# A change to a kernel

A Trainium2 kernel in Tile. Each change is traced through the code before it is run; then its result is given, and at the end why.

## The inputs

From the reference program:

~~~python
D_MODEL = 1024
BATCH = 1
SEQ = 256
DEPTH = 4
CHUNK = 64
N_MIXERS = 3
N_RET = (DEPTH + 2) // 3
N_CONV = (DEPTH + 1) // 3
N_SB = DEPTH // 3
RET_HEADS = 4
RET_DK = D_MODEL // RET_HEADS
RET_DV = 2 * D_MODEL // RET_HEADS
ROPE_BASE = 10000.0
CONV_WIDTH = 31
SB_HEADS = 16
SB_DH = D_MODEL // SB_HEADS
SB_BLOCK = 128
D_FF = 4 * D_MODEL
EPS = 1e-6
kernel_name = "hybrid_ret_conv_stickbreak_trunk"
_drawn_inputs = setup_inputs
def setup_inputs(seed: int = 0) -> dict:
    key = jax.random.key(seed)
    ks = iter(jax.random.split(key, 32))
    f32 = jnp.float32
    def nrm(shape, scale):
        return jax.random.normal(next(ks), shape, f32) * scale
    def gain(shape):
        return 1.0 + 0.02 * jax.random.normal(next(ks), shape, f32)
    D = D_MODEL
    return {
        "x": jax.random.normal(next(ks), (BATCH, SEQ, D), f32),
        "norm_mix": gain((DEPTH, D)),
        "norm_ffn": gain((DEPTH, D)),
        "ret_w_in": nrm((N_RET, D, 6 * D), D ** -0.5),
        "ret_q_norm": gain((N_RET, RET_DK)),
        "ret_k_norm": gain((N_RET, RET_DK)),
        "ret_gn_w": gain((N_RET, 2 * D)),
        "ret_gn_b": nrm((N_RET, 2 * D), 0.01),
        "ret_w_out": nrm((N_RET, 2 * D, D), (2 * D) ** -0.5),
        "conv_pw1_w": nrm((N_CONV, D, 2 * D), D ** -0.5),
        "conv_pw1_b": nrm((N_CONV, 2 * D), 0.01),
        "conv_dw_w": nrm((N_CONV, CONV_WIDTH, D), CONV_WIDTH ** -0.5),
        "conv_dw_b": nrm((N_CONV, D), 0.01),
        "conv_ln_w": gain((N_CONV, D)),
        "conv_ln_b": nrm((N_CONV, D), 0.01),
        "conv_pw2_w": nrm((N_CONV, D, D), D ** -0.5),
        "conv_pw2_b": nrm((N_CONV, D), 0.01),
        "sb_w_in": nrm((N_SB, D, 3 * D), D ** -0.5),
        "sb_q_norm": gain((N_SB, SB_DH)),
        "sb_k_norm": gain((N_SB, SB_DH)),
        "sb_w_out": nrm((N_SB, D, D), D ** -0.5),
        "ffn_w1": nrm((DEPTH, D, D_FF), D ** -0.5),
        "ffn_w2": nrm((DEPTH, D_FF, D), D_FF ** -0.5),
        "final_norm": gain((D,)),
    }
def setup_inputs(seed=0):
    import zlib
    import numpy as np
    out = dict(_drawn_inputs(seed))
    spreads = {}
    factors = {'ret_q_norm': 3.941,
     'ret_k_norm': 3.81,
     'ret_gn_w': 3.886,
     'ret_gn_b': 7.832,
     'conv_pw1_b': 8.0,
     'conv_dw_b': 5.859,
     'conv_ln_w': 5.426,
     'conv_ln_b': 8.0,
     'conv_pw2_b': 7.444,
     'sb_q_norm': 28.374,
     'sb_k_norm': 27.884,
     'final_norm': 8.431}
    for name, (base, spread) in spreads.items():
        noise = np.random.default_rng([zlib.crc32(name.encode()), seed]).standard_normal(out[name].shape)
        drawn = base * np.exp(spread * noise) if base else spread * noise
        out[name] = __import__('jax').numpy.asarray(drawn.astype(out[name].dtype))
    for name, factor in factors.items():
        out[name] = (out[name] * factor).astype(out[name].dtype)
    return out
~~~

## The kernel

This version passes the check below. Parts that the changes do not touch are left out, as marked.

~~~python
import numpy as np
from contextlib import ExitStack
import concourse.bass as bass
import concourse.tile as tile
from concourse import mybir
from concourse._compat import with_exitstack
F32 = mybir.dt.float32
F32R = mybir.dt.float32r
I32 = mybir.dt.int32
AF = mybir.ActivationFunctionType
ALU = mybir.AluOpType
AX = mybir.AxisListType
P = 128
D = 1024
S = 256
DFF = 4096
DEPTH = 4
NM = 3
RH = 4
DK = 256
DV = 512
CH = 64
CW = 31
CW0 = 25
SH = 16
DH = 64
EPS = 1e-6
DST = 6
SB_ORDER = (
# ... lines 30 to 34 left out
PET = (2, 3, 4, 5, 6, 7)
DVT = (0, 1)
NG = 8
HW = S + NG - 1
SW = P + NG // 2 - 1
HL = S + CW
RAWW = 8 * HW
MANUAL = {mybir.EngineType.DVE, mybir.EngineType.PE, mybir.EngineType.Pool, mybir.EngineType.Activation}
NEG = -1e30
OUT_ORDER = [(kb, p) for g in (0, 2) for kb in range(4) for p in (g, g + 1)]
def _b_pair(name, l, c0, nkb):
    return [(name, l, "b", kb, c0) for kb in range(nkb)]
# ... lines 47 to 86 left out
PLAN = _plan()
NUNIT = len(PLAN)
UPC = 2
NCHUNK = NUNIT // UPC
# ... lines 91 to 101 left out
        o.reshape(P, nk, nc_)[...] = blk.reshape(nk, P, nc_).transpose(1, 0, 2)
    return out
def _param_cols():
    off, cols = 0, {}
    def add(key, n):
        nonlocal off
        cols[key] = off
        off += n
# ... lines 110 to 120 left out
    add("pw2b", 8)
    add("sq", 1)
    add("sk", 1)
    return cols, off
PCOL, NPCOL = _param_cols()
NP0 = 2 * DEPTH * 8
def _pack_params(inp):
    out = np.zeros((P, NPCOL), np.float32)
    def put(key, vec):
        v = vec.reshape(-1, P).T
        out[:, PCOL[key] : PCOL[key] + v.shape[1]] = v
    put("norm_mix", inp["norm_mix"])
    put("norm_ffn", inp["norm_ffn"])
# ... lines 134 to 151 left out
    put("pw2b", inp["conv_pw2_b"][0])
    out[:DH, PCOL["sq"]] = inp["sb_q_norm"][0]
    out[DH:, PCOL["sq"]] = inp["sb_q_norm"][0]
    out[:DH, PCOL["sk"]] = inp["sb_k_norm"][0]
    out[DH:, PCOL["sk"]] = inp["sb_k_norm"][0]
    return out
def _const_cols():
    off, cols = 0, {}
    for key, n in [
        ("id", P), ("neg", P), ("U", P), ("m1", P), ("sc", 4), ("o32", 32), ("id32", 32), ("sel", 4),
        ("cos", S), ("sin", S), ("D", RH * 384),
    ]:
        cols[key] = off
        off += n
    return cols, off
CCOL, NCCOL = _const_cols()
def _consts():
    out = np.zeros((P, NCCOL), np.float32)
    def put(key, a):
        out[:, CCOL[key] : CCOL[key] + a.shape[1]] = a
    r = np.arange(P)
    put("id", np.eye(P))
# ... lines 174 to 177 left out
    put("id32", np.tile(np.eye(32), (4, 1)))
    put("sel", (r[:, None] // 32 == np.arange(4)[None, :]) / 32)
    put("sc", np.tile(np.array([[1 / 1024, 1 / 512, 1 / 256, 1 / 128]]), (P, 1)))
# ... lines 181 to 187 left out
    same = key // CH == tok // CH
# ... lines 189 to 194 left out
def v3(ap, a, b):
    return ap.rearrange("p (a b) -> p a b", a=a, b=b)
class Trunk:
    def __init__(self, ctx, tc, xT, w, prm, cst, fin, gn, out):
        self.tc, self.nc = tc, tc.nc
        self.w_d, self.out_d, self.x_d, self.fin_d, self.gn_d = w, out, xT, fin, gn
        pool = lambda name, bufs, **k: ctx.enter_context(tc.tile_pool(name=name, bufs=bufs, **k))
# ... lines 202 to 217 left out
        self.prm0 = self.cp.tile([P, NP0], F32, name="prm0", tag="prm0")
        self.prm = self.cp.tile([P, NPCOL - NP0], F32, name="prm", tag="prm")
        self.cst = self.cp.tile([P, NCCOL], F32, name="cst", tag="cst")
        self.rawt = self.raw.tile([P, RAWW], F32, name="raw0", tag="raw")
        self.raw1 = self.raw.tile([P, RAWW], F32, name="raw1", tag="raw")
        self.ones = self.tmp().bitcast(mybir.dt.bfloat16)[:, :512]
        nc.gpsimd.memset(self.ones, 1.0)
        self.warm(11)
        self.x = []
        for p in range(4):
            t = self.cp.tile([P, 512], F32, name=f"x{p}", tag=f"x{p}")
            nc.sync.dma_start(t, xT[:, p * 512 : (p + 1) * 512])
            self.x.append(t)
            if p == 0:
                nc.sync.dma_start(self.prm0, prm[:, :NP0])
            s = slice((p % 2) * 1024, (p % 2 + 1) * 1024)
            nc.sync.dma_start((self.rawt, self.raw1)[p // 2][:, s], w[p // 2][:, s])
        n = CCOL["D"]
# ... lines 236 to 239 left out
    def warm(self, n):
        ps = self.mis()
        for _ in range(n):
            self.tc.keep_in_program_order(
                self.nc.tensor.matmul(ps, self.ones[:, :P], self.ones, start=True, stop=True, skip_group_check=True)
            )
    def nm(self, s):
        self.n += 1
        return f"{s}_{self.n}"
    def c(self, key, n, o=0):
        return self.cst[:, CCOL[key] + o : CCOL[key] + o + n]
    def p(self, key, o=0, n=1):
        a = PCOL[key] + o
        return self.prm0[:, a : a + n] if a < NP0 else self.prm[:, a - NP0 : a - NP0 + n]
    def sc(self, k):
        return self.c("sc", 1, {1024: 0, 512: 1, 256: 2, 128: 3}[k])
    def acc(self):
        return self.acc_p.tile([P, 512], F32, name=self.nm("acc"), tag="acc")
    def mis(self):
        return self.mis_p.tile([P, 512], F32, name=self.nm("mis"), tag="mis")
    def bigt(self, dt=F32):
        return self.big.tile([P, 512], dt, name=self.nm("big"), tag="big")
    def tmp(self, n=512, dt=F32):
        return self.t2.tile([P, 4 * SW], dt, name=self.nm("t2"), tag="t2")[:, :n]
    def col(self, n, tag):
        return self.colp.tile([P, n], F32, name=self.nm(tag), tag=tag)
    def unit(self, key):
        return self.unit_lo(self.unit_hi(key))
    def unit_hi(self, key):
# ... lines 269 to 271 left out
        if o == 0 and self.un:
            self.rawt = self.raw1
            if self.un > UPC:
                self.rawt = self.raw.tile([P, RAWW], F32, name=self.nm("raw"), tag="raw")
# ... lines 276 to 284 left out
        hi = self.wp.tile([P, 1024], F32R, name=self.nm("wh"), tag="wh")
        lo = self.wp.tile([P, 1024], F32R, name=self.nm("wl"), tag="wl")
        n = 512 if self.un < 2 * UPC else 1024
        cuts = [slice(i, i + n) for i in range(0, 1024, n)]
        for s in cuts:
            nc.scalar.copy(hi[:, s], src[:, s])
        self.un += 1
        return hi, lo, src, cuts
    def unit_lo(self, u):
        hi, lo, src, cuts = u
        for s in cuts:
            self.nc.vector.tensor_sub(lo[:, s], src[:, s], hi[:, s])
        return hi, lo
    def unit_raw(self, key, tag, eng=None):
        n = PLAN.index(key)
        o = n % UPC * 1024
        t = self.wp.tile([P, 1024], F32, name=self.nm(tag), tag=tag)
        (eng or self.nc.sync).dma_start(t, self.w_d[n // UPC][:, o : o + 1024])
        return t
    def table(self, name):
        self.tc.keep_in_program_order(self.nc.scalar.preload_act_table_set(name))
    def split(self, src, eng="act"):
        nc = self.nc
        o = self.bigt(F32R)
        (nc.scalar.copy if eng == "act" else nc.vector.tensor_copy)(o[:, :S], src)
        nc.vector.tensor_sub(o[:, S:], src, o[:, :S])
        return o
# ... lines 312 to 326 left out
    def colsum(self, dst, src, sc, start=True, stop=True):
        return self.nc.tensor.matmul(dst, src, sc, start=start, stop=stop, skip_group_check=True)
    def bcast(self, cols, tag, bufs=2, keep=False):
        nc = self.nc
        ps = self.mis()
        for t in range(2):
            mm = nc.tensor.matmul(
                ps[:, t * P : (t + 1) * P], cols[:, t : t + 1].to_broadcast([P, P]), self.id, start=True, stop=True
            )
            if keep:
                self.tc.keep_in_program_order(mm)
        b = self.bc.tile([P, S], F32, name=self.nm(tag), tag=tag, bufs=bufs)
        nc.scalar.copy(b, ps[:, :S])
        return b
    def bcast_1(self, c, out):
        nc = self.nc
        ps = self.mis()
        nc.tensor.matmul(ps[:, :P], c.to_broadcast([P, P]), self.id, start=True, stop=True)
        nc.scalar.copy(out, ps[:, :P])
    def b2(self, b):
        return b.unsqueeze(1).to_broadcast([P, 2, S])
    def norm_begin(self):
        self.z = [None] * 8
        self.sq = None
    def norm_pair(self, p, wkey, wo, sq=True):
        nc = self.nc
        x = self.x[p]
        if wkey is not None:
            for j in range(2):
                s = slice(j * S, (j + 1) * S)
                wc = self.p(wkey, wo + 2 * p + j)
                z = self.zp.tile([P, 512], F32R, name=self.nm("z"), tag=f"z{2 * p + j}")
                nc.scalar.activation(out=z[:, :S], in_=x[:, s], func=AF.Copy, scale=wc)
                nc.vector.scalar_tensor_tensor(
                    out=z[:, S:], in0=x[:, s], scalar=wc, in1=z[:, :S], op0=ALU.mult, op1=ALU.subtract
                )
                self.z[2 * p + j] = z
        if sq:
            self.norm_sq(p)
    def norm_sq(self, p):
        nc = self.nc
        q = self.tmp()
        nc.scalar.activation(out=q, in_=self.x[p], func=AF.Square)
        if self.sq is None:
            self.sq = q
        else:
            a = self.tmp()
            (nc.vector if p == 3 and self.quick else nc.gpsimd).tensor_add(a, self.sq, q)
            self.sq = a
    def norm_r(self, halves=True):
        nc = self.nc
        sq, n = self.sq, 2
        if halves:
            sq, n = sq[:, :S], 1
            nc.gpsimd.tensor_add(sq, sq, self.sq[:, S:])
        ps = self.mis()
        for t in range(2):
            for j in range(n):
                self.colsum(ps[:, t : t + 1], sq[:, j * S + t * P : j * S + (t + 1) * P], self.sc(1024), j == 0, j == n - 1)
        m = self.col(2, "rm")
        nc.vector.tensor_scalar(out=m, in0=ps[:, :2], scalar1=EPS, scalar2=None, op0=ALU.add)
# ... lines 388 to 390 left out
    def norm_rb(self):
        nc = self.nc
        sq = self.sq[:, :S]
        nc.gpsimd.tensor_add(sq, sq, self.sq[:, S:])
        ps = self.mis()
        nc.tensor.matmul(ps[:, :S], self.c("m1", P), sq, start=True, stop=True)
        b = self.bc.tile([P, S], F32, name=self.nm("rb"), tag="rb")
        nc.vector.tensor_scalar(out=b, in0=ps[:, :S], scalar1=-1.0 / D, scalar2=EPS, op0=ALU.mult, op1=ALU.add)
        nc.vector.reciprocal(out=b, in_=b)
        return b
    def zs(self, k):
        return self.z[k]
    def mm_b(self, ps, w, acts, k0, first, last, before=None):
        nc = self.nc
        wh, wl = v3(w[0], 4, 256), v3(w[1], 4, 256)
        for kk in range(4):
            if before is not None:
                before(kk)
            a = acts(k0 + kk)
            ah, al = a[:, :S], a[:, S:]
            for m in range(2):
                o = ps[:, m * S : (m + 1) * S]
                cs = slice(m * P, (m + 1) * P)
                st = first and kk == 0 and m == 0
                en = last and kk == 3
# ... lines 416 to 419 left out
    def mm_w(self, ps, w, acts, k0, first, last, keep=False, before=None):
        nc = self.nc
        wh, wl = v3(w[0], 4, 256), v3(w[1], 4, 256)
        kw = dict(skip_group_check=True)
        for kk in range(4):
            if before is not None:
                before(k0 + kk)
            a = acts(k0 + kk)
            for m in range(2):
                cs = slice(m * P, (m + 1) * P)
                mm = nc.tensor.matmul(ps[m][:, :S], wl[:, kk, cs], a[:, :S], start=first and kk == 0, stop=False, **kw)
                if keep:
# ... lines 432 to 435 left out
    def pair_b(self, name, l, c0, acts, nkb=2):
        ps = self.acc()
        for kb in range(nkb):
            w = self.unit((name, l, "b", kb, c0))
            self.mm_b(ps, w, acts, kb * 4, kb == 0, kb == nkb - 1)
        return ps
    def pair_w(self, name, l, c0, acts, nkb=2, **keep):
        nc = self.nc
        ps = [self.acc(), self.acc()]
        for kb in range(nkb):
            w = self.unit((name, l, "b", kb, c0))
            self.mm_w(ps, w, acts, kb * 4, kb == 0, kb == nkb - 1, **keep)
        return self.sum_w(ps)
# ... lines 449 to 451 left out
        def onto(a):
            t = self.tmp()
            nc.vector.tensor_mul(v3(t, 2, S), v3(a, 2, S), self.b2(rb))
            nc.vector.tensor_add(x, x, t)
# ... lines 456 to 464 left out
    def sum_w(self, ps):
        nc = self.nc
        o = self.tmp()
        for m in range(2):
            s = slice(m * S, (m + 1) * S)
            nc.scalar.copy(o[:, s], ps[m][:, S:])
            nc.vector.tensor_add(o[:, s], ps[m][:, :S], o[:, s])
        return o
    def pairs_qk(self, name, l, c0):
        nc = self.nc
        ps = [[self.acc(), self.acc()], [self.mis(), self.mis()]]
        kw = dict(skip_group_check=True)
        for kb in range(4):
            w = self.unit((name, l, "qk", kb, c0))
            wh, wl = v3(w[0], 2, 512), v3(w[1], 2, 512)
            for kk, e in ((0, 0), (0, 1), (1, 0), (1, 1)) if kb < 3 else ((0, 0), (1, 0), (0, 1), (1, 1)):
                k = kb * 2 + kk
                z = self.zs(k)
                for m in range(2):
                    cs = slice(e * 256 + m * P, e * 256 + (m + 1) * P)
                    o = ps[e][m]
                    nc.tensor.matmul(o, wh[:, kk, cs], z, start=k == 0, stop=False, **kw)
                    nc.tensor.matmul(o[:, :S], wl[:, kk, cs], z[:, :S], start=False, stop=k == 7, **kw)
        return [self.sum_w(ps[0]), self.sum_w(ps[1])]
    def res_pairs(self, name, l, acts, nkb, group, evac, before=None):
        for g in range(4 // group):
            ps = [self.acc() for _ in range(group)]
            for kb in range(nkb):
                if before is not None:
                    before(kb)
                for p in range(group):
                    w = self.unit((name, l, "b", kb, (g * group + p) * 256))
                    self.mm_b(ps[p], w, acts, kb * 4, kb == 0, kb == nkb - 1)
                    if kb == nkb - 1:
                        evac(g * group + p, ps[p])
    def ffn(self, i, nxt):
# ... lines 501 to 503 left out
        def act(ps):
            t = self.tmp()
            if last:
                nc.vector.scalar_tensor_tensor(
                    out=v3(t, 2, S), in0=v3(ps, 2, S), scalar=0.0, in1=self.b2(rb[0]), op0=ALU.max, op1=ALU.mult
                )
            else:
                nc.scalar.activation(out=t, in_=ps, func=AF.Relu)
            s = self.tmp()
            nc.scalar.activation(out=s, in_=t, func=AF.Square)
            h.extend((self.split(s[:, :S], "dve"), self.split(s[:, S:], "dve")))
        def factor(k):
            if k == (2 if last else 0):
                rb.append(self.bcast(self.r, "rb", keep=True) if last else self.norm_rb())
                for x in held:
                    act(x)
        held = []
        for p in range(16):
# ... lines 522 to 527 left out
            if last and p == 0:
                with self.tc.high_priority():
                    self.norm_r(False)
        acts = lambda k: h[k]
# ... lines 532 to 545 left out
    def final(self, i, acts):
        nc = self.nc
        kw = dict(skip_group_check=True)
        self.table("sqrt_and_others")
        gain = [self.bigt() for _ in range(2)]
        for c in range(2):
            nc.sync.dma_start(gain[c], self.fin_d[:, c * 512 : (c + 1) * 512])
        rows = []
        f = self.cp.tile([P, 24], F32, name="fin", tag="fin")
        for c in range(2):
# ... lines 556 to 565 left out
            for kb, kk, t in steps:
                if kb not in w:
                    w[kb] = self.unit(("ffn_w2", i, "a", kb, c * 512))
                wh, wl = v3(w[kb][0], 2, 512), v3(w[kb][1], 2, 512)
                a = acts(kb * 2 + kk)
                s, sl = slice(t * P, (t + 1) * P), slice(S + t * P, S + (t + 1) * P)
                for n, (l, r) in enumerate(((a[:, s], wh), (a[:, s], wl), (a[:, sl], wh))):
                    self.tc.keep_in_program_order(nc.tensor.matmul(
                        ps[t], l, r[:, kk], start=False, stop=kb * 2 + kk == 31 and n == 2, **kw
                    ))
            if c == 0:
                for t in range(2):
                    q, g, sm = self.tmp(), self.tmp(), f[:, t : t + 1]
                    nc.scalar.activation(out=q, in_=ps[t], func=AF.Square, accum_out=sm)
                    nc.vector.tensor_mul(g, ps[t], gain[c])
                    rows.append(g)
# ... lines 582 to 585 left out
        y = []
        with self.tc.manual_schedule(engines={mybir.EngineType.DVE, mybir.EngineType.Activation}):
            for t in range(2):
                q = self.tmp()
                sm, rt, mh, yt, u = (f[:, k + t : k + t + 1] for k in (6, 8, 10, 12, 14))
                nc.scalar.activation(out=q, in_=ps[t], func=AF.Square, accum_out=sm)
                nc.scalar.activation(out=rt, in_=sm, func=AF.Sqrt, scale=1 / D, bias=f[:, 2 + t : 3 + t])
                nc.vector.tensor_scalar(
                    out=mh, in0=sm, scalar1=-0.5 / D, scalar2=f[:, 4 + t : 5 + t], op0=ALU.mult, op1=ALU.add
# ... lines 595 to 599 left out
                nc.vector.scalar_tensor_tensor(out=g, in0=ps[t], scalar=yt, in1=gain[1], op0=ALU.mult, op1=ALU.mult)
                nc.scalar.activation(out=rows[t], in_=rows[t], func=AF.Copy, scale=yt)
                r = slice(t * P, (t + 1) * P)
                nc.sync.dma_start(self.out_d[r, 512:], g)
                (nc.scalar if t else nc.sync).dma_start(self.out_d[r, :512], rows[t])
    def retention(self, j, nxt):
# ... lines 606 to 611 left out
        for h in range(RH):
            for isk in range(2):
                if j == h == 0:
                    if not isk:
                        first = self.pairs_qk("ret_w_in", j, 0)
                    ps = first[isk]
                else:
                    ps = (self.pair_w if j else self.pair_b)("ret_w_in", j, isk * D + h * DK, self.zs)
                sq = self.tmp()
                nc.scalar.activation(out=sq, in_=ps, func=AF.Square)
                g = self.tmp()
                for e in range(2):
                    s = slice(e * S, (e + 1) * S)
                    nc.scalar.activation(
                        out=g[:, s], in_=ps[:, s], func=AF.Copy, scale=self.p(("rk" if isk else "rq", j), e)
                    )
                if not isk:
                    sst.append(self.bigt())
                nc.gpsimd.tensor_add(sst[h][:, isk * S : (isk + 1) * S], sq[:, :S], sq[:, S:])
                if j == h == isk == 0:
                    for p in range(4):
                        self.norm_sq(p)
                if (h, isk) == ((0, 0) if j else (2, 0)):
                    self.norm_r()
                    ssq = self.mis()
                mc, ms = self.tmp(), self.tmp()
                nc.vector.tensor_mul(v3(mc, 2, S), v3(g, 2, S), cosb)
                nc.vector.tensor_mul(v3(ms, 2, S), v3(g, 2, S), sinb)
                o = self.bigt()
                nc.vector.tensor_sub(o[:, :S], mc[:, :S], ms[:, S:])
                nc.vector.tensor_add(o[:, S:], ms[:, :S], mc[:, S:])
                (k if isk else q).append(o)
        sr, sm = self.mis(), self.tmp()
        for h in (3, 0, 1, 2):
# ... lines 646 to 648 left out
        nc.scalar.copy(sm, sr)
        for isk in range(2):
            for t in range(2):
                o = isk * S + t * P
                self.colsum(ssq[:, t * 8 + isk * 4 : t * 8 + isk * 4 + 4], sm[:, o : o + P], self.c("sel", 4))
        m = self.col(16, "qkm")
        for t in range(2):
# ... lines 656 to 671 left out
        v, A = [], []
        for h in range(RH):
# ... lines 674 to 678 left out
            for t in range(2):
                raw, sm = self.tmp(), self.col(1, "vs")
                nc.scalar.activation(out=raw, in_=pv[t], func=AF.Copy, accum_out=sm)
                mu = self.col(1, "vm")
                nc.vector.tensor_scalar(out=mu, in0=sm, scalar1=1.0 / DV, scalar2=None, op0=ALU.mult)
                nc.vector.tensor_scalar(out=raw, in0=raw, scalar1=mu[:, 0:1], scalar2=None, op0=ALU.subtract)
                vh, vl = self.bigt(F32R), self.bigt(F32R)
                nc.scalar.copy(vh, raw)
                nc.vector.tensor_sub(vl, raw, vh)
# ... lines 688 to 699 left out
            for t, (c0, c1) in enumerate(((0, S), (S, S + P))):
# ... lines 701 to 703 left out
                )
            a1 = self.bigt(F32R)
            nc.scalar.copy(a1[:, :P], a[1])
            nc.vector.tensor_sub(a1[:, P : 2 * P], a[1], a1[:, :P])
            A.append((self.split(a[0]), a1))
        y = []
        for h in range(RH):
# ... lines 711 to 713 left out
            for t in range(2):
                ah, al = a0[:, t * P : (t + 1) * P], a0[:, S + t * P : S + (t + 1) * P]
                nc.tensor.matmul(yb[t], ah, vh, start=True, stop=False, **kw)
                nc.tensor.matmul(yb[t], ah, vl, start=False, stop=False, **kw)
                nc.tensor.matmul(yb[t], al, vh, start=False, stop=not t, **kw)
            nc.tensor.matmul(yb[1], a1[:, :P], vh1, start=False, stop=False, **kw)
            nc.tensor.matmul(yb[1], a1[:, :P], vl1, start=False, stop=False, **kw)
            nc.tensor.matmul(yb[1], a1[:, P : 2 * P], vh1, start=False, stop=True, **kw)
            m, sm = self.col(2, "vm2"), self.col(2, "vsq")
            for t in range(2):
                sq = self.tmp()
                nc.scalar.activation(out=sq, in_=yb[t], func=AF.Square, accum_out=sm[:, t : t + 1])
            fh = v3(fq, 2, 4)[:, :, h]
            nc.vector.scalar_tensor_tensor(
# ... lines 728 to 731 left out
            G = self.col(2, "G")
            nc.vector.tensor_mul(G, rs, fh)
            gn = [self.bigt() for _ in range(2)]
            for n in range(2):
                o = ((j * RH + h) * 2 + n) * DV
                nc.sync.dma_start(gn[n], self.gn_d[:, o : o + DV])
            pg = [self.acc(), self.acc()]
            for kb in range(4):
                w = self.unit(("ret_w_in", j, "a", kb, 4 * D + h * DV))
                self.mm_a(pg, w, kb)
            pt = [self.mis(), self.mis()]
            for t in range(2):
                sg, u = self.bigt(), self.tmp()
                nc.scalar.activation(out=sg, in_=pg[t], func=AF.Silu, scale=self.r[:, t : t + 1])
                nc.vector.scalar_tensor_tensor(
                    out=u, in0=yb[t], scalar=G[:, t : t + 1], in1=gn[0], op0=ALU.mult, op1=ALU.mult
# ... lines 748 to 750 left out
                for d in range(4):
                    o = (d % 2) * S + t * P
                    nc.tensor.transpose(pt[d // 2][:, o : o + P], u[:, d * P : (d + 1) * P], self.id)
            y += [self.split(pt[d // 2][:, (d % 2) * S : (d % 2 + 1) * S]) for d in range(4)]
        evac = self.out_begin(nxt)
        ps = {}
# ... lines 757 to 764 left out
    def out_begin(self, nxt, bias=None):
        nc = self.nc
        self.norm_begin()
        def evac(p, ps):
            x = self.x[p]
            if bias is None:
                nc.vector.tensor_add(x, ps, x)
            else:
                for f in range(2):
                    s = slice(f * S, (f + 1) * S)
                    xs = x[:, s].rearrange("p (a e) -> p e a", e=2)
                    nc.vector.scalar_tensor_tensor(
                        out=xs, in0=v3(ps[:, s], 2, P), scalar=self.p(bias, 2 * p + f), in1=xs, op0=ALU.add, op1=ALU.add,
                    )
            self.norm_pair(p, *nxt)
        return evac
    def out_proj(self, name, l, y, nkb, group, nxt, bias=None, before=None):
        self.res_pairs(name, l, lambda k: y[k], nkb, group, self.out_begin(nxt, bias), before)
    def mm_a(self, ps, w, kb):
        nc = self.nc
        wh, wl = v3(w[0], 2, 512), v3(w[1], 2, 512)
        for kk in range(2):
            k = kb * 2 + kk
            z = self.zs(k)
            zh, zl = z[:, :S], z[:, S:]
            for t in range(2):
                s = slice(t * P, (t + 1) * P)
                nc.tensor.matmul(ps[t], zh[:, s], wh[:, kk], start=k == 0, stop=False, skip_group_check=True)
                nc.tensor.matmul(ps[t], zh[:, s], wl[:, kk], start=False, stop=False, skip_group_check=True)
                nc.tensor.matmul(ps[t], zl[:, s], wh[:, kk], start=False, stop=k == 7, skip_group_check=True)
    def conv(self, j, nxt):
# ... lines 796 to 801 left out
        v0, v1, v2 = (self.p("dwp", f * n, n) for f in range(3))
        nc.gpsimd.tensor_sub(v2, v1, v2)
        nc.gpsimd.tensor_sub(v1, v1, v0)
        for i, d in enumerate(PET):
            strip[d] = []
            for v in (v0, v1, v2):
                o = self.bigt()
                nc.gpsimd.tensor_mul(
                    v3(o, 16, 32), self.c("id32", 32).unsqueeze(1).to_broadcast([P, 16, 32]),
                    v[:, i * 16 : (i + 1) * 16].unsqueeze(2).to_broadcast([P, 16, 32]),
                )
                strip[d].append(o)
        def spread(d0, step):
            t = self.raw.tile([P, RAWW], F32, name=self.nm("raw"), tag="raw")
            for d in range(d0, d0 + 2, step):
                rows = self.dram.tile([step, 4, 32, HL], F32, name=self.nm("hd"), tag=f"hd{step}")
# ... lines 818 to 828 left out
        def gate_in(p, pg):
            u, sg = self.tmp(), self.tmp()
            nc.vector.tensor_mul(v3(u, 2, S), v3(pg, 2, S), self.b2(rb))
            for f in range(2):
                s = slice(f * S, (f + 1) * S)
                nc.scalar.activation(out=sg[:, s], in_=u[:, s], func=AF.Sigmoid, bias=self.p("pw1b", 8 + 2 * p + f))
            return sg
        def glu(p, pa, sg):
            va = self.tmp()
            nc.vector.tensor_mul(v3(va, 2, S), v3(pa, 2, S), self.b2(rb))
            for f in range(2):
                s = slice(f * S, (f + 1) * S)
                o = self.bigt()
                nc.gpsimd.memset(o[:, :CW], 0.0)
                nc.vector.scalar_tensor_tensor(
                    out=o[:, CW : CW + S], in0=va[:, s], scalar=self.p("pw1b", 2 * p + f), in1=sg[:, s],
                    op0=ALU.add, op1=ALU.mult,
                )
                hc.append(o)
        def pairsum(d):
            hs4[d] = self.tmp(4 * SW)
            e = v3(h4[d], 4, HW)[:, :, : 2 * SW].rearrange("p j (k e) -> p j k e", e=2)
            nc.gpsimd.tensor_add(v3(hs4[d], 4, SW), e[:, :, :, 0], e[:, :, :, 1])
        def hs(h, o=0):
            return slice(o + h * P, o + (h + 1) * P)
        tap = lambda t, w: hc[t][:, w + 1 : w + 1 + S]
        byhalf = lambda a: a.rearrange("p (a e) -> p e a", e=2)
        wc = lambda t, w: self.p("dww", DVT.index(t) * CW + w)
        db = lambda t: self.p("dwb", t)
        kw = dict(skip_group_check=True)
        cc = [self.bigt() for _ in range(8)]
        halves = lambda t, n: (t[:, :n], t[:, S : S + n])
        r0, r1 = halves(self.mis(), S), halves(self.bigt(), S)
        def tap_dve(t, w, a, first):
            if first:
                nc.vector.tensor_scalar(out=a, in0=tap(t, w), scalar1=wc(t, w), scalar2=None, op0=ALU.mult)
            else:
                nc.vector.scalar_tensor_tensor(out=a, in0=tap(t, w), scalar=wc(t, w), in1=a, op0=ALU.mult, op1=ALU.add)
        def tap_pool(t, w, a, first):
            pr = a if first else self.prp.tile([P, S], F32, name=self.nm("pr"), tag="pr")
            if w:
                nc.scalar.activation(out=pr, in_=tap(t, w), func=AF.Copy, scale=wc(t, w))
            else:
                nc.scalar.activation(out=pr, in_=tap(t, w), func=AF.Identity, scale=wc(t, w), bias=db(t))
            if not first:
                nc.gpsimd.tensor_add(a, a, pr)
        pw1 = [(c + p * 256, kb) for p in range(4) for c in (D, 0) for kb in range(2)]
        w = {}
        def fetch(n):
            if n < len(pw1):
                w[n] = self.unit(("conv_pw1_w", j, "b", pw1[n][1], pw1[n][0]))
        key = lambda kb, p: ("conv_pw2_w", j, "b", kb, p * 256)
        at = [0, 0]
        def taps(n, m):
            for k, (tap_, t, r, c) in enumerate(((tap_dve, 0, r0, n), (tap_pool, 1, r1, m))):
                for x in range(at[k], min((CW0, CW)[t], at[k] + c)):
                    tap_(t, x, r[x % 2], x < 2)
                at[k] += c
        def taps_0(a, b):
            for x in range(a, b):
                tap_pool(0, x, r1[0], x == CW0)
        with self.tc.manual_schedule(engines={mybir.EngineType.PE, mybir.EngineType.DVE}):
            for n in range(4):
                fetch(n)
# ... lines 893 to 920 left out
        def taps_pe(d, f, gs=range(NG // 2)):
            if (d, 0) not in pb:
                b = self.acc()
                for i in range(3):
# ... lines 925 to 937 left out
        L = {}
        lnb, lnr = (self.bc.tile([P, S], F32, name=self.nm(k), tag=k, bufs=1) for k in ("lnb", "lnr"))
        def square(d, *h):
            s = hs(h[0]) if h else slice(0, S)
            nc.scalar.activation(out=cc[d][:, S:][:, s], in_=cc[d][:, s], func=AF.Square)
        def stats(h, *ds):
            if ("st", h) not in L:
                L["st", h] = self.mis()
            for d in ds:
                o = 32 * (d % 4)
                nc.tensor.matmul(
                    L["st", h][o : o + 32, :S], self.c("o32", 32), v3(cc[d], 2, S)[:, :, hs(h)],
                    start=d < 4, stop=d >= 4, **kw,
                )
        def stats_out(h):
            L["sm", h] = self.tmp(S)
            nc.scalar.copy(L["sm", h], L["st", h][:, :S])
            L["sc", h] = self.mis()
        def cols(h):
            for e in range(2):
                self.colsum(L["sc", h][:, e : e + 1], L["sm", h][:, hs(e)], self.sc(128), e == 0, True)
        def mean_in(h):
            L["mc", h] = self.col(1, "lnc")
            nc.vector.tensor_copy(L["mc", h], L["sc", h][:, :1])
        def mean_out(h):
            self.bcast_1(L["mc", h], lnb[:, hs(h)])
        def scale_in(h):
            mc, m2, m = L["mc", h], self.col(1, "lnm2"), self.col(1, "lnm")
            nc.vector.tensor_mul(m2, mc, mc)
            nc.vector.scalar_tensor_tensor(
                out=m, in0=L["sc", h][:, 1:2], scalar=EPS, in1=m2, op0=ALU.add, op1=ALU.subtract
            )
            L["rs", h] = self.rsqrt(m, 1, "v")
        def scale_out(h):
            self.bcast_1(L["rs", h], lnr[:, hs(h)])
        def sum_1():
            nc.gpsimd.tensor_add(v3(cc[1][:, :S], 2, P), byhalf(r1[0]), byhalf(r1[1]))
        def shift_a():
            L["ps"] = self.mis()
            for t in range(2):
                self.colsum(L["ps"][:, t : t + 1], cc[1][:, t * P : (t + 1) * P], self.sc(128))
        def shift_b():
            L["s0"] = self.col(2, "lns")
            nc.vector.tensor_copy(L["s0"], L["ps"][:, :2])
        def shift_bb():
            L["s"] = self.bcast(L["s0"], "Gb")
        def shift_c():
            nc.gpsimd.tensor_sub(cc[1][:, :S], cc[1][:, :S], L["s"])
        def fin_0(a, b):
            c = v3(cc[0][:, :S], 2, P)
            nc.vector.scalar_tensor_tensor(
                out=c, in0=byhalf(a), scalar=db(0), in1=v3(L["s"], 2, P), op0=ALU.add, op1=ALU.subtract
            )
            nc.vector.tensor_add(c, c, byhalf(b))
        def fin_1():
            c = v3(cc[0][:, :S], 2, P)
            nc.vector.tensor_add(c, c, byhalf(r1[0]))
        def fin_a(d, f, h=None):
            t, src = slice(0, S) if h is None else hs(h), pb[d, f]
            n = 2 if h is None else 1
            nc.vector.scalar_tensor_tensor(
                out=v3(cc[d][:, t], n, P), in0=src.unsqueeze(1).to_broadcast([P, n, P]), scalar=db(d),
                in1=v3(L["s"][:, t], n, P), op0=ALU.add, op1=ALU.subtract,
            )
        def fin_b(d, f, h, sq=True):
            c = cc[d][:, hs(h)]
            nc.vector.tensor_add(c, c, pb[d, f])
            if sq:
                square(d, h)
        def swish_mean(t, *ds):
            for d in ds:
                c = cc[d][:, t]
                nc.vector.tensor_sub(c, c, lnb[:, t])
        def swish(t, *ds, fn=None):
            for d in ds:
                c = cc[d][:, t]
                nc.vector.tensor_mul(c, c, lnr[:, t])
                ak = dict(in_=c, func=AF.Silu, scale=self.p("lnw", d), bias=self.p("lnb", d))
                if fn is not None:
                    nc.scalar.activation(out=fn(d), **ak)
                nc.scalar.activation(out=c, **ak)
        y = {}
        def swish_hl(*ds):
            def hi(d):
                y[d] = self.bigt(F32R)
                return y[d][:, :S]
            a = slice(0, S)
            swish(a, ds[0], fn=hi)
            for d, e in zip(ds, ds[1:] + (None,)):
                if e is not None:
                    swish(a, e, fn=hi)
                nc.vector.tensor_sub(y[d][:, S:], cc[d][:, a], y[d][:, a])
        def mm_h(p, kks, h):
            for kk in kks:
                w = v3(W[p], 4, 256)
                for m in range(2):
                    nc.tensor.matmul(
                        ps[p][:, m * S : (m + 1) * S][:, hs(h)], w[:, kk, m * P : (m + 1) * P], cc[kk][:, hs(h)],
                        start=kk == m == h == 0, stop=False, **kw,
                    )
        with self.tc.manual_schedule(engines=MANUAL):
            glu(3, pa, sg)
            spread(6, 1)
            W = []
            def fetch_w():
                p = len(W)
                W.append(self.unit_raw(key(0, p), ("wh", "wl")[p % 2], nc.scalar))
# ... lines 1045 to 1054 left out
            pairsum(4)
            pairsum(5)
            taps_0(CW0, CW0 + 4)
            shift_bb()
            taps_0(CW0 + 4, CW)
            self.table("silu_and_others")
            taps(CW, 0)
            taps_pe(2, 2)
            shift_c()
            taps_pe(4, 1)
            for d in (2, 3):
                fin_a(d, 0)
                fin_b(d, 1, 0, d == 3)
                if d == 2:
                    fin_b(d, 2, 1, False)
                    square(d)
            taps_pe(5, 1)
            square(1)
            fin_0(*r0)
            taps_pe(4, 0)
            taps_pe(5, 0)
            for d in (4, 5):
                fin_a(d, 0)
                fin_b(d, 1, 0)
                if d == 4:
                    fin_1()
                    square(0)
            fetch_w()
            pairsum(6)
            taps_pe(6, 1)
            taps_pe(6, 0)
            fin_a(6, 0)
            fin_b(6, 1, 0)
            fetch_w()
            stats(0, 0, 1, 2, 3, 4, 5)
            pairsum(7)
            taps_pe(7, 1)
            taps_pe(7, 0)
            fin_a(7, 0, 0)
            fin_b(7, 1, 0)
            fin_a(7, 0, 1)
            taps_pe(3, 2)
            fin_b(3, 2, 1)
            fetch_w()
            taps_pe(4, 2, range(2))
            stats(0, 6, 7)
            stats_out(0)
            fetch_w()
            taps_pe(4, 2, range(2, 4))
            fin_b(4, 2, 1)
            cols(0)
            mean_in(0)
            scale_in(0)
            taps_pe(5, 2)
            mean_out(0)
            taps_pe(6, 2, range(2))
            swish_mean(hs(0), 0, 1, 2, 3)
            scale_out(0)
            taps_pe(6, 2, range(2, 4))
            swish(hs(0), 0, 1, 2, 3)
            taps_pe(7, 2)
            for d in (5, 6, 7):
                fin_b(d, 2, 1)
            stats(1, 0, 1, 2, 3, 4)
            ps = [self.acc() for _ in range(4)]
            mm_h(0, range(3), 0)
            stats(1, 5, 6, 7)
            stats_out(1)
            mm_h(0, range(3, 4), 0)
            mm_h(1, range(1), 0)
            cols(1)
            mean_in(1)
            mm_h(1, range(1, 2), 0)
            mm_h(1, range(2, 3), 0)
            mean_out(1)
            W1 = [self.unit_hi(key(1, p)) for p in range(2)]
            scale_in(1)
            swish_mean(hs(1), 0, 1, 2, 3)
            mm_h(1, range(3, 4), 0)
            mm_h(2, range(2), 0)
            scale_out(1)
            mm_h(2, range(2, 4), 0)
            mm_h(3, range(4), 0)
            swish(hs(1), 0, 1, 2, 3)
            W1 = [self.unit_lo(u) for u in W1]
            for p in range(4):
                mm_h(p, range(4), 1)
            swish_mean(slice(0, S), 4, 5, 6, 7)
            swish_hl(4, 5, 6, 7)
            W1 += [self.unit(key(1, p)) for p in (2, 3)]
        evac = self.out_begin(nxt, "pw2b")
        for p in range(4):
            self.mm_b(ps[p], W1[p], lambda k: y[k], 4, False, True)
            evac(p, ps[p])
    def stick(self, j, nxt):
        nc = self.nc
        self.table("natural_log_exp_and_others")
        kw = dict(skip_group_check=True)
        Ur, m1r, idr, negr = (self.cp.tile([P, P], F32R, name=f"{k}r", tag=f"{k}r") for k in ("U", "m1", "id", "neg"))
        for t, key in ((Ur, "U"), (m1r, "m1"), (idr, "id"), (negr, "neg")):
            nc.vector.tensor_copy(t, self.c(key, P))
        G = {}
        def proj(b, kb):
            if kb == 0:
                G["p", b] = self.acc(), self.acc()
            w = self.unit(("sb_w_in", j, "qk", kb, b * 256))
            self.mm_a(G["p", b], w, kb)
        def rnorm():
            self.norm_r(False)
            G["r64"], G["rr"] = self.col(2, "r64"), self.col(4, "rr")
            nc.vector.tensor_scalar(out=G["r64"], in0=self.r2, scalar1=1.0 / DH, scalar2=None, op0=ALU.mult)
            rr = v3(G["rr"], 2, 2)
            nc.vector.tensor_scalar(out=rr[:, :, 0], in0=self.r, scalar1=DH ** -0.5, scalar2=None, op0=ALU.mult)
            nc.vector.tensor_copy(rr[:, :, 1], self.r)
        def norm(b):
            pss = G["p", b]
            m = self.col(16, "qkm")
            for t in range(2):
                sq = self.tmp()
                nc.scalar.activation(out=sq, in_=pss[t], func=AF.Square)
                ss = self.col(8, f"sbs{t}")
                nc.vector.tensor_reduce(out=ss, in_=v3(sq, 8, DH), op=ALU.add, axis=AX.X)
                nc.vector.tensor_scalar(
                    out=m[:, t * 8 : t * 8 + 8], in0=ss, scalar1=G["r64"][:, t : t + 1], scalar2=EPS,
                    op0=ALU.mult, op1=ALU.add,
                )
            rs = self.rsqrt(m, 16, "qk")
            f = self.col(16, "sbf")
            nc.vector.tensor_mul(v3(f, 4, 4), v3(rs, 4, 4), G["rr"].unsqueeze(2).to_broadcast([P, 4, 4]))
            for t in range(2):
                sc = self.tmp()
                nc.vector.tensor_mul(
                    v3(sc, 8, DH), v3(pss[t], 8, DH), f[:, t * 8 : t * 8 + 8].unsqueeze(2).to_broadcast([P, 8, DH])
                )
                G["sc", b, t] = sc
        def trans(b, isk=1):
            pt = self.mis()
            for pr in range(2):
                for t in range(2):
                    nc.tensor.transpose(
                        pt[:, pr * S + t * P : pr * S + (t + 1) * P],
                        G["sc", b, t][:, isk * S + pr * P : isk * S + (pr + 1) * P], self.id,
                    )
            G["qk"[isk], b] = self.bigt()
            nc.scalar.activation(out=G["qk"[isk], b], in_=pt, func=AF.Copy, scale=self.p(("sq", "sk")[isk]))
            if not isk:
                G["f", b] = f = self.bigt()
                nc.gpsimd.memset(f, 0.0)
                for e in range(2):
                    r = slice(e * DH, (e + 1) * DH)
                    nc.scalar.activation(
                        out=v3(f[r, e * S : (e + 1) * S], 2, P), in_=v3(pt, 2, S)[r, :, P:], func=AF.Copy,
                        scale=self.p("sq")[r],
                    )
        def logits(b):
            z2, z0, z1 = self.mis(), self.mis(), self.mis()
            zb = G["z", b] = [z0, z1, z2]
            kT, qT = G["k", b], G["q", b]
            for e in range(2):
                for pr in range(2):
                    o = (2 * e + pr) * P
                    nc.tensor.matmul(
                        zb[2][:, o : o + P], kT[:, pr * S + P : (pr + 1) * S], G["f", b][:, o : o + P],
                        start=o == 0, stop=False, **kw,
                    )
            def mask(z):
                n = z.shape[1]
                nc.tensor.matmul(z, idr, negr.unsqueeze(1).to_broadcast([P, n, P]), start=False, stop=True, **kw)
            mask(v3(zb[2], 4, P))
            for pr in range(2):
                for e in range(2):
                    r = slice(e * DH, (e + 1) * DH)
                    nc.tensor.matmul(
                        zb[e][:, pr * S : (pr + 1) * S], kT[r, pr * S : pr * S + P], qT[r, pr * S : (pr + 1) * S],
                        start=pr == 0, stop=False, **kw,
                    )
            for e in range(2):
                mask(v3(zb[e], 2, S)[:, :, :P])
        def soft(b):
            zb = G["z", b]
            for i in (2, 0, 1):
                ab, ex, ln, l = self.tmp(), self.tmp(), self.tmp(), self.tmp()
                nc.scalar.activation(out=ab, in_=zb[i], func=AF.Abs)
                nc.scalar.activation(out=ex, in_=ab, func=AF.Exp, scale=-1.0)
                nc.scalar.activation(out=ln, in_=ex, func=AF.Ln, bias=1.0)
                nc.vector.scalar_tensor_tensor(out=l, in0=zb[i], scalar=0.0, in1=ln, op0=ALU.max, op1=ALU.add)
                lh, ll = self.bigt(F32R), self.bigt(F32R)
                nc.vector.tensor_copy(lh, l)
                nc.vector.tensor_sub(ll, l, lh)
                G["l", b, i] = lh, ll
        def weights(b, i):
            zb = G["z", b]
            for x in G["l", b, i]:
                nc.tensor.matmul(zb[i], Ur, x, start=False, stop=True, **kw)
            if i < 2:
                o = v3(zb[i], 2, S)[:, :, P:]
                for x in G["l", b, 2]:
                    nc.tensor.matmul(o, m1r, v3(x[:, i * S : (i + 1) * S], 2, P), start=False, stop=True, **kw)
            G["A", b, i] = self.bigt()
            nc.scalar.activation(out=G["A", b, i], in_=zb[i], func=AF.Exp)
        def values(cb, kb):
            if kb == 0:
                G["pv", cb] = self.acc(), self.acc()
            pv = G["pv", cb]
            w = self.unit(("sb_w_in", j, "a", kb, 2 * D + cb * 512))
            self.mm_a(pv, w, kb)
            if kb == 3:
                for t in range(2):
                    G["v", cb, t] = self.bigt()
                    nc.scalar.activation(out=G["v", cb, t], in_=pv[t], func=AF.Copy, scale=self.r[:, t : t + 1])
        def mix(b):
            A = [G["A", b, i] for i in range(3)]
            yb = self.mis()
            for h in range(4):
                pr, e = divmod(h, 2)
                hd = b * 4 + h
                vs = slice((hd % 8) * DH, (hd % 8 + 1) * DH)
                o = yb[e * DH : (e + 1) * DH, pr * S : (pr + 1) * S]
                nc.tensor.matmul(
                    o, G["v", hd // 8, 0][:, vs], A[e][:, pr * S : (pr + 1) * S], start=True, stop=False, **kw
                )
                nc.tensor.matmul(
                    o[:, P:], G["v", hd // 8, 1][:, vs], A[2][:, (2 * e + pr) * P : (2 * e + pr + 1) * P], start=False, stop=True, **kw
                )
            G["y"] += [self.split(yb[:, :S]), self.split(yb[:, S:])]
        G["y"] = []
        table = {
            "p": proj, "r": rnorm, "n": norm, "u": lambda b: trans(b, 0), "t": trans, "l": logits, "s": soft, "w": weights, "v": values, "m": mix
        }
        def go(steps):
            for step in steps.split():
                table[step[0]](*(int(c) for c in step[1:]))
        def between(kb):
            if kb == 1:
                go(SB_ORDER[1])
        with self.tc.manual_schedule(engines={mybir.EngineType.PE}):
            go(SB_ORDER[0])
            self.out_proj("sb_w_out", j, G["y"], 2, 4, nxt, before=between)
    def run(self):
        self.table("silu_and_others")
        self.quick = False
        self.norm_begin()
        for p in range(4):
            self.norm_pair(p, "norm_mix", 0, False)
        for i in range(DEPTH):
            kind, j = i % NM, i // NM
            self.quick = False
            (self.retention, self.conv, self.stick)[kind](j, ("norm_ffn", i * 8))
            self.quick = (i + 1) % NM == 1
            self.ffn(i, ("norm_mix", (i + 1) * 8) if i + 1 < DEPTH else None)
@with_exitstack
def trunk_kernel(ctx: ExitStack, tc: tile.TileContext, *args):
    Trunk(ctx, tc, *args).run()
def kernel(**inputs):
    import concourse.bacc as _bacc
    from concourse.bass_utils import run_bass_kernel_spmd as _run
    inp = {k: np.asarray(a) for k, a in inputs.items()}
    xT = np.ascontiguousarray(inp["x"][0].T.reshape(8, P, S).transpose(1, 0, 2).reshape(P, 8 * S))
    arrays = {
        "in_x": xT,
        "in_w": _pack_weights(inp),
        "in_prm": _pack_params(inp),
        "in_cst": _consts(),
        "in_fin": np.ascontiguousarray(np.broadcast_to(inp["final_norm"], (P, D))),
        "in_gn": np.ascontiguousarray(
            np.broadcast_to(
                np.stack([inp["ret_gn_w"].reshape(2, RH, DV), inp["ret_gn_b"].reshape(2, RH, DV)], 2).reshape(-1),
                (P, 4 * RH * DV),
            )
        ),
    }
    nc = _bacc.Bacc("TRN2", target_bir_lowering=False, num_devices=1)
    args = [
        nc.dram_tensor(n, a.shape, mybir.dt.from_np(a.dtype), kind="ExternalInput").ap() for n, a in arrays.items()
    ]
    args.append(nc.dram_tensor("out_0", (S, D), F32, kind="ExternalOutput").ap())
    with tile.TileContext(nc, schedule_with_timeline_sim=True) as tc:
        trunk_kernel(tc, *args)
    r = _run(nc, [arrays], core_ids=[0])
    o = r.results[0]["out_0"]
    return o.reshape(1, S, D)
~~~

## The check

Each version is built for the chip and then run in the instruction-level simulator with its race detector on. The run must end, and the outputs must be finite and agree with the reference within bounds. A version can fail by a data race, a semaphore race, a deadlock, NaN or inf, wrong values, a read of memory that it has not written, or a refusal by the build. The simulator fills memory that was never written with NaN and refuses most reads of bytes that still belong to an earlier tile. Tile gives a tile its slot at its first write; tiles of one tag take their slots in the order in which the code first writes them, while other ready work may be reordered; a deadlock over slots is found when the kernel is built. The race detector takes semaphore waits and drains, with what follows from them, as order. Queue order serves between TensorE's matmuls and transposes, except in the row-tile case below; on another engine it does not order a compute instruction's write after an earlier compute instruction's read, whatever the distance. It also counts as data races, when nothing orders them, two engines on one PSUM bank and 32-partition quadrant, reads included; two matmuls from different row tiles of one tiling mode into one bank and quadrant; and two Pool instructions in which different Q7 cores both read or both write the same 16 partitions, the cores being counted from each operand's start partition. A wait on an engine's compute instruction covers its earlier compute instructions. Most reads of SBUF or PSUM bytes last written under another tensor's name are refused, padding included.

## Change 1, to the kernel above

~~~diff
--- before.py
+++ after.py
@@ -1210,26 +1210,26 @@
             z2, z0, z1 = self.mis(), self.mis(), self.mis()
             zb = G["z", b] = [z0, z1, z2]
             kT, qT = G["k", b], G["q", b]
+            def mask(z):
+                n = z.shape[1]
+                nc.tensor.matmul(z, idr, negr.unsqueeze(1).to_broadcast([P, n, P]), start=True, stop=False, **kw)
+            mask(v3(z2, 4, P))
+            for e in range(2):
+                mask(v3(zb[e], 2, S)[:, :, :P])
             for e in range(2):
                 for pr in range(2):
                     o = (2 * e + pr) * P
                     nc.tensor.matmul(
                         zb[2][:, o : o + P], kT[:, pr * S + P : (pr + 1) * S], G["f", b][:, o : o + P],
-                        start=o == 0, stop=False, **kw,
+                        start=False, stop=False, **kw,
                     )
-            def mask(z):
-                n = z.shape[1]
-                nc.tensor.matmul(z, idr, negr.unsqueeze(1).to_broadcast([P, n, P]), start=False, stop=True, **kw)
-            mask(v3(zb[2], 4, P))
             for pr in range(2):
                 for e in range(2):
                     r = slice(e * DH, (e + 1) * DH)
                     nc.tensor.matmul(
                         zb[e][:, pr * S : (pr + 1) * S], kT[r, pr * S : pr * S + P], qT[r, pr * S : (pr + 1) * S],
-                        start=pr == 0, stop=False, **kw,
+                        start=False, stop=False, **kw,
                     )
-            for e in range(2):
-                mask(v3(zb[e], 2, S)[:, :, :P])
         def soft(b):
             zb = G["z", b]
             for i in (2, 0, 1):
@@ -1251,7 +1251,8 @@
                 for x in G["l", b, 2]:
                     nc.tensor.matmul(o, m1r, v3(x[:, i * S : (i + 1) * S], 2, P), start=False, stop=True, **kw)
             G["A", b, i] = self.bigt()
-            nc.scalar.activation(out=G["A", b, i], in_=zb[i], func=AF.Exp)
+            with self.tc.high_priority():
+                nc.scalar.activation(out=G["A", b, i], in_=zb[i], func=AF.Exp)
         def values(cb, kb):
             if kb == 0:
                 G["pv", cb] = self.acc(), self.acc()
~~~

### Trace

1. The hunks.
 - Hunk 1, `logits`: `mask` is now defined first and issued for `z2`, `zb[0]`, `zb[1]` before any q·k product. Its flags go from `start=False, stop=True` to `start=True, stop=False`. The product matmuls lose `start=o == 0` and `start=pr == 0`. Touched: three PSUM tiles of tag `mis`, each [128, 512] F32 (2 KiB, one bank).
 - Hunk 2, `weights`: the Exp that writes `G["A", b, i]` (tag `big`) goes under `self.tc.high_priority()`.

2. Bank z2. `mask(v3(z2, 4, P))` has n = 4, so one matmul of 512 columns on 128 partitions with start. The Trainium skill, on PSUM, states that a starting matmul clears the written-bits of the whole 2 KiB bank on the quadrants it writes, overwrites, and sets the bits of its columns. Bits 0..511 end set. The four products follow at o = 0 (e=0, pr=0), 128, 256 and 384, each with `start=False`, so each adds to its mask block. Every column receives mask + product once.

3. Banks z0 and z1. `v3(zb[e], 2, S)[:, :, :P]` names columns 0..127 and 256..383. Does the strided start leave columns 128..255 and 384..511 with stale bits, so that the products add to an earlier tile's data? The clear covers the whole bank whichever bytes are written. The product for pr=0 covers 0..255: it adds on 0..127 and overwrites 128..255. For pr=1 it covers 256..511: it adds on 256..383 and overwrites the rest. The old code needed the same bank-wide clear, since pr=1 had `start=False` on columns that pr=0 never wrote. All 512 columns are defined before `soft` reads them.

4. Values. The sum was product + mask and is now mask + product. Unmasked entries begin at 0, since identity times 0 is 0, then gain the product; masked ones hold about -1e30, which swallows a product of ordinary size in either order. The contents of `neg` are set in left-out lines, but the operands `idr` and `negr` are unchanged.

5. Row tiles. The product for e reads `r = slice(e * DH, (e + 1) * DH)`, so e=0 uses rows 0..63 and e=1 rows 64..127. Do two row tiles of one mode meet in one bank? e=0 writes only `zb[0]` and e=1 only `zb[1]`. The mask is a 128-row matmul, another tiling mode, and the old code put the same pair in one bank in the opposite order. The Trainium skill, on TensorE, states that matmuls start and complete in program order, so the clearing mask precedes the products. This also settles the order that the `start` flag needs.

6. Missing stop. No matmul in `logits` now carries stop before `soft` reads the banks. The Trainium skill, on PSUM, says that last_mm has no observable effect and that a synchronised read mid-group is allowed. `skip_group_check=True` stays in `kw` on each call. In `pairs_qk` the high half likewise never receives a stop, yet `sum_w` reads it.

7. Operands and their writers. `idr` and `negr` are written by `nc.vector.tensor_copy(t, self.c(key, P))` at the head of `stick`, before any step runs. `kT`, `qT` and `G["f", b]` come from `trans`, as earlier. The mask's types and shapes are unaltered.

8. Slots. First writes in tag `mis` went z2, z0, z1 and still do. z0 and z1 are claimed ahead of z2's products, on a PE held in program order. Could a claim wait on something that needs those products? Slots for these claims come free through readers of earlier tiles (such as `trans` and previous `weights`), all earlier in the code and none consuming this block's z2. No cycle forms, whatever the left-out pool size.

9. High priority. Exp still needs `zb[i]` after the Ur and m1r matmuls, through a tracked dependency, and `mix` reads A afterwards. The first-write order within `big` follows the code, so priority cannot let A overtake an earlier `big` tile. Abs, Exp and Ln run under the table loaded at the start of `stick`; Exp depends on Ln's results through `l`, so it cannot precede that load. PE stays manual, ACT does not, so moving Exp conflicts with no fixed order.

10. Weighing. The riskiest new access is the product's `start=False` write onto columns 128..255 of `zb[e]`, which no mask writes. The bank-wide clear of `start=True` makes it an overwrite. No fault stands; the forecast is a pass, with the absent stop as the small remainder.

Verdict before the run: it passes the check (chance of passing: 89 in 100).

### Result

The version passed the check.

## Why change 1 passed

A near version failed with a data race:

~~~text
PsumBankConflict: PSUM bank conflict (core 0): PE WRITE(mis_1320_7409) and the earlier PE WRITE(mis_1320_7409) both use PSUM bank 5, partitions 0-31, and nothing orders them: the earlier instruction is PE instruction #4261 and engine PE is only synchronized with PE instructions through #4244. PSUM collision: two Tensor Engine matmuls from different row tiles (stationary operands at SBUF partitions 0 and 64, tiling mode 64x128) write the same PSUM bank quadrant (partitions 0-127 and 0-127) without ordering. The PE array runs different row tiles of one tiling mode concurrently; on trn2 this is NRT error 1004 (PSUM_COLLISION) at 4 or more fp32 columns per matmul and silently wrong sums at 1-2 c [cut]
~~~

From that version to this one:

~~~diff
--- before.py
+++ after.py
@@ -1198,4 +1198,13 @@
             G["qk"[isk], b] = self.bigt()
             nc.scalar.activation(out=G["qk"[isk], b], in_=pt, func=AF.Copy, scale=self.p(("sq", "sk")[isk]))
+            if not isk:
+                G["f", b] = f = self.bigt()
+                nc.gpsimd.memset(f, 0.0)
+                for e in range(2):
+                    r = slice(e * DH, (e + 1) * DH)
+                    nc.scalar.activation(
+                        out=v3(f[r, e * S : (e + 1) * S], 2, P), in_=v3(pt, 2, S)[r, :, P:], func=AF.Copy,
+                        scale=self.p("sq")[r],
+                    )
         def logits(b):
             z2, z0, z1 = self.mis(), self.mis(), self.mis()
@@ -1208,19 +1217,18 @@
             for e in range(2):
                 mask(v3(zb[e], 2, S)[:, :, :P])
-            def near(e, pr):
-                r, o = slice(e * DH, (e + 1) * DH), (2 * e + pr) * P
-                nc.tensor.matmul(
-                    z2[:, o : o + P], kT[r, pr * S + P : (pr + 1) * S], qT[r, pr * S + P : (pr + 1) * S],
-                    start=False, stop=False, **kw,
-                )
-            def far(e, pr):
-                r, o = slice(e * DH, (e + 1) * DH), pr * S
-                nc.tensor.matmul(
-                    zb[e][:, o : o + S], kT[r, o : o + P], qT[r, o : o + S], start=False, stop=False, **kw,
-                )
-            for f, e, pr in (
-                (near, 0, 0), (near, 0, 1), (far, 1, 0), (far, 0, 0), (far, 1, 1), (far, 0, 1), (near, 1, 0), (near, 1, 1)
-            ):
-                f(e, pr)
+            for e in range(2):
+                for pr in range(2):
+                    o = (2 * e + pr) * P
+                    nc.tensor.matmul(
+                        zb[2][:, o : o + P], kT[:, pr * S + P : (pr + 1) * S], G["f", b][:, o : o + P],
+                        start=False, stop=False, **kw,
+                    )
+            for pr in range(2):
+                for e in range(2):
+                    r = slice(e * DH, (e + 1) * DH)
+                    nc.tensor.matmul(
+                        zb[e][:, pr * S : (pr + 1) * S], kT[r, pr * S : pr * S + P], qT[r, pr * S : (pr + 1) * S],
+                        start=False, stop=False, **kw,
+                    )
         def soft(b):
             zb = G["z", b]
~~~

The place that could break is z2, the one bank that takes products of both head halves e = 0 and e = 1. Here each product reads `kT[:, pr * S + P : (pr + 1) * S]`, all 128 partitions, against `G["f", b]`. That tile is zeroed by `nc.gpsimd.memset(f, 0.0)` and then filled only in rows `r` for columns `e * S : (e + 1) * S`, so the other head adds zero and every z2 matmul uses the full 128 rows.

In the near version `near` used `kT[r, ...]` and `qT[r, ...]`, so z2 received 64-row matmuls from partitions 0 and 64. The message names exactly that: both writes on one `mis` tile, operands at partitions 0 and 64, mode 64x128. Only z2 fits, since `far` writes `zb[e]` with one row tile each. The rule comes from the message and from the PSUM skill page: different row tiles of one tiling mode may not write one bank and quadrant unordered. Interposed matmuls to other banks did not order them.

The new flags hold by the PSUM page: a starting mask clears the whole bank's bits, so products add on masked columns and overwrite columns 128..255 and 384..511 of `zb[e]`.

The trace in hindsight. The forecast was right. Steps 2 and 3 decided the change's own flag risk. Step 5 asked the row-tile question but answered it only for z0 and z1; z2, the bank where the near version failed, is closed by `kT[:, ...]`, which that step did not cite.

Step 8 is false in "No cycle forms, whatever the left-out pool size": z2, z0 and z1 are live together until `weights`, so at least 3 `mis` slots are needed. Its claim that earlier readers are "all earlier in the code" also rests on the left-out `SB_ORDER`.

The result settles the doubts on the missing stop and the raised priority for the simulator only; on a chip they are not run.

To carry over. When matmuls into a shared PSUM bank are reordered or reflagged, check the partition range of each stationary operand for every bank, and check that the first matmul issued there is the one that starts and clears it.
